# A change to a kernel

A Trainium2 kernel in raw Bass. Each change is traced through the code before it is run; then its result is given, and at the end why.

## The inputs

From the reference program:

~~~python
D_MODEL = 1024
BATCH = 1
SEQ = 256
DEPTH = 2
N_A = DEPTH // 2
N_B = DEPTH - N_A
N_DENSE = (DEPTH + 1) // 2
N_MOE = DEPTH // 2
MEM_LEN = 256
HEAD_DIM = 64
MEM_HEADS = 4
MEM_DIM = MEM_HEADS * HEAD_DIM
MIX_DIM = D_MODEL - MEM_DIM
GLA_HEADS = 4
GLA_DV = MIX_DIM // GLA_HEADS
GLA_DK = GLA_DV // 2
GLA_KDIM = GLA_HEADS * GLA_DK
GLA_GATE_RANK = 16
GLA_GATE_NORM = 16.0
GLA_CHUNK = 64
DIFF_HEADS = MIX_DIM // (2 * HEAD_DIM)
DIFF_VDIM = 2 * HEAD_DIM
Q_BLOCK = 128
ROPE_THETA = 10000.0
FFN_DENSE = 2816
N_EXPERTS = 8
TOP_K = 2
FFN_EXPERT = 3584
MOE_BLOCK = 256
EPS = 1e-6
A_SPLITS = (GLA_KDIM, 2 * GLA_KDIM, 2 * GLA_KDIM + MIX_DIM, 2 * GLA_KDIM + 2 * MIX_DIM,
            2 * GLA_KDIM + 2 * MIX_DIM + GLA_GATE_RANK)
W_IN_A = 2 * GLA_KDIM + 2 * MIX_DIM + GLA_GATE_RANK + MEM_DIM
W_IN_B = MIX_DIM + MEM_DIM
kernel_name = "yoco_gla_diffattn_moe_memory"
_drawn_inputs = setup_inputs
def setup_inputs(seed: int = 0) -> dict:
    key = jax.random.key(seed)
    ks = list(jax.random.split(key, 32))
    it = iter(ks)
    def normal(shape, scale):
        return jax.random.normal(next(it), shape, jnp.float32) * scale
    def w(shape, fan_in):
        return normal(shape, fan_in ** -0.5)
    def gain(shape):
        return 1.0 + normal(shape, 0.02)
    return {
        "x": normal((BATCH, SEQ, D_MODEL), 1.0),
        "mem": normal((BATCH, MEM_LEN, D_MODEL), 1.0),
        "g_mix": gain((DEPTH, D_MODEL)),
        "g_ffn": gain((DEPTH, D_MODEL)),
        "w_mem_kv": w((DEPTH, D_MODEL, 2 * MEM_DIM), D_MODEL),
        "w_out": w((DEPTH, D_MODEL, D_MODEL), D_MODEL),
        "w_in_a": w((N_A, D_MODEL, W_IN_A), D_MODEL),
        "w_gk_up": w((N_A, GLA_GATE_RANK, GLA_KDIM), GLA_GATE_RANK),
        "b_gk": normal((N_A, GLA_KDIM), 0.01),
        "g_gla": gain((N_A, GLA_DV)),
        "g_kv": gain((D_MODEL,)),
        "w_kv": w((D_MODEL, 2 * MIX_DIM), D_MODEL),
        "w_in_b": w((N_B, D_MODEL, W_IN_B), D_MODEL),
        "lambda_q1": normal((N_B, HEAD_DIM), 0.1),
        "lambda_k1": normal((N_B, HEAD_DIM), 0.1),
        "lambda_q2": normal((N_B, HEAD_DIM), 0.1),
        "lambda_k2": normal((N_B, HEAD_DIM), 0.1),
        "g_subln": gain((N_B, DIFF_VDIM)),
        "w_dense_gate": w((N_DENSE, D_MODEL, FFN_DENSE), D_MODEL),
        "w_dense_up": w((N_DENSE, D_MODEL, FFN_DENSE), D_MODEL),
        "w_dense_down": w((N_DENSE, FFN_DENSE, D_MODEL), FFN_DENSE),
        "w_router": w((N_MOE, D_MODEL, N_EXPERTS), D_MODEL),
        "w_exp_gate": w((N_MOE, N_EXPERTS, D_MODEL, FFN_EXPERT), D_MODEL),
        "w_exp_up": w((N_MOE, N_EXPERTS, D_MODEL, FFN_EXPERT), D_MODEL),
        "w_exp_down": w((N_MOE, N_EXPERTS, FFN_EXPERT, D_MODEL), FFN_EXPERT),
        "g_final": gain((D_MODEL,)),
    }
def setup_inputs(seed=0):
    import zlib
    import numpy as np
    out = dict(_drawn_inputs(seed))
    spreads = {}
    factors = {'b_gk': 8.0, 'g_kv': 3.203, 'g_subln': 2.723, 'g_final': 2.809}
    for name, (base, spread) in spreads.items():
        noise = np.random.default_rng([zlib.crc32(name.encode()), seed]).standard_normal(out[name].shape)
        drawn = base * np.exp(spread * noise) if base else spread * noise
        out[name] = __import__('jax').numpy.asarray(drawn.astype(out[name].dtype))
    for name, factor in factors.items():
        out[name] = (out[name] * factor).astype(out[name].dtype)
    return out
~~~

## The kernel

This version passes the check below. Parts that the changes do not touch are left out, as marked.

~~~python
import math
from contextlib import ExitStack
import concourse.bass as bass
from concourse import mybir
F32 = mybir.dt.float32
F32R = mybir.dt.float32r
U32 = mybir.dt.uint32
I32 = mybir.dt.int32
ALU = mybir.AluOpType
ACT = mybir.ActivationFunctionType
AX = mybir.AxisListType
P = 128
D = 1024
S = 256
KT = D // P
TT = S // P
# ... lines 17 to 22 left out
F_DENSE, F_EXP, NE = 2816, 3584, 8
# ... lines 24 to 26 left out
SLOT = 2048
RAW = 7
# ... lines 29 to 32 left out
def prefill_slots(w):
    slots, first = [], {}
    def add(stage, src, k0, kt, n0, n):
# ... lines 36 to 69 left out
STEPS = F_EXP // 512
PER_EXPERT = 6 * STEPS
def trunk(nc, x, mem, g_mix, g_ffn, w_mem_kv, w_out, w_in_a, w_gk_up, b_gk, g_gla, g_kv, w_kv, w_in_b,
          lambda_q1, lambda_k1, lambda_q2, lambda_k2, g_subln, w_dense_gate, w_dense_up, w_dense_down,
          w_router, w_exp_gate, w_exp_up, w_exp_down, g_final, consts, out):
    W = dict(w_mem_kv=w_mem_kv, w_out=w_out, w_in_a=w_in_a, w_kv=w_kv, w_in_b=w_in_b,
             w_dense_gate=w_dense_gate, w_dense_up=w_dense_up, w_dense_down=w_dense_down, w_router=w_router)
# ... lines 77 to 82 stand in the diff
            return ctx.enter_context(nc.sbuf_tensor(name, shape, dt))
        def sem(name):
            return ctx.enter_context(nc.semaphore(name))
        raw = sb("raw", [P, RAW, SLOT])
        ones = sb("ones", [P, P])
        small = sb("small", [P, 136])
        rsc = sb("rsc", [P, 8, TT, NE])
        idx8 = sb("idx8", [P, TT, 8], U32)
        route_gate = sb("route_gate", [P, TT, NE + 1])
        route_rank = sb("route_rank", [P, TT, NE])
        flag = sb("flag", [1, 8], I32)
# ... lines 94 to 96 left out
        xres = sb("xres", [P, TT, D])
        H = sb("H", [P, TT, D])
        gain = sb("gain", [P, D])
# ... lines 100 to 102 left out
        ps = ctx.enter_context(nc.psum_tensor("ps", [P, 8, 512], F32))
# ... lines 104 to 121 left out
        e_wlo = sb("e_wlo", [P, E_SPLIT, SLOT], F32R)
        oh = sb("oh", [P, TT, P])
        ohT = sb("ohT", [P, S], F32R)
# ... lines 125 to 130 stand in the diff
        cos_sin = cst[:, C_ROPE:C_ROPE + 128].rearrange("p (t c d) -> p t c d", t=TT, c=2)
        eps = cst[:, C_EPS:C_EPS + 1]
        ss, rms, rs = small[:, 0:2], small[:, 2:4], small[:, 4:6]
        nmax, rsum = small[:, 8:14], small[:, 20:26]
        rinv = small[:, 128:136]
        lamc = small[:, 32:40]
# ... lines 137 to 142 stand in the diff
        ge, gf, qi, ki = (T[0:GDK, i, :] for i in range(4, 8))
        state = [T[0:GDK, i, 0:3 * GDV].rearrange("p (n v) -> p n v", n=3) for i in (2, 5)]
        kdT = [T[:, i, 576:768].rearrange("p (t n) -> p t n", t=TT) for i in (2, 5)]
# ... lines 146 to 157 left out
        rope_t = [buf[:, 0, :, :].rearrange("p a b -> p (a b)")[:, 0:384] for buf in (kmT, vm)]
        diff_o = flatT[:, 0:1536].rearrange("p (t n) -> p t n", t=TT)
# ... lines 160 to 165 stand in the diff
        ident_in = sem("ident_in")
        const_in = sem("const_in")
# ... lines 168 to 171 left out
        gain_in = sem("gain_in")
        raw_in = [sem(f"raw_in{r}") for r in range(RAW)]
        hi_ready = sem("hi_ready")
        lo_ready = sem("lo_ready")
        slot_used = sem("slot_used")
# ... lines 177 to 232 left out
        gated = sem("gated")
# ... lines 234 to 240 left out
        routed = sem("routed")
        zeroed = sem("zeroed")
        zeros_out = sem("zeros_out")
        rows_ready = sem("rows_ready")
# ... lines 245 to 248 left out
        oh_ready = sem("oh_ready")
        oh_turned = sem("oh_turned")
# ... lines 251 to 255 left out
        e_hr = sem("e_hr")
        e_tr = sem("e_tr")
# ... lines 258 to 263 stand in the diff
        cur_done = sem("cur_done")
        dve_step = sem("dve_step")
# ... lines 266 to 325 left out
        def _(sp):
            with nc.allow_non_contiguous_dma(reason="the identity is a block of the constants"):
                sp.dma_start(ident, consts[:, C_ID:C_ID + P]).then_inc(ident_in, 16)
            sp.dma_start(H[:, 0, :], mem[0, 0:P, :]).then_inc(mem_in[0], 16)
            for s, (src, k0, kt, n0, n) in enumerate(slots):
                if s == 2:
                    sp.dma_start(H[:, 1, :], mem[0, P:2 * P, :]).then_inc(mem_in[1], 16)
                if s == 5:
                    with nc.allow_non_contiguous_dma(reason="the other blocks of the constants"):
                        sp.dma_start(cst[:, C_IOTA:C_N], consts[:, C_IOTA:C_N]).then_inc(const_in, 16)
                    sp.dma_start(xres[:, :, :], x[0].rearrange("(t p) d -> p t d", p=P)).then_inc(x_in, 16)
                if s >= RAW:
                    sp.wait_ge(lo_ready, s - RAW + 1)
                with nc.allow_non_contiguous_dma(reason="router columns"):
                    sp.dma_start(shaped(raw, s % RAW, kt, n),
                                 src.rearrange("(k p) n -> p k n", p=P)[:, k0:k0 + kt, n0:n0 + n])\
                      .then_inc(raw_in[s % RAW], 16)
            def expert_loads(sweep):
                base = NPRE + sweep * NE * PER_EXPERT
                with sp.Fori(0, NE) as e:
                    u = 0
                    for j in range(STEPS + 1):
                        for wgt in ((w_exp_gate, w_exp_up) if j < STEPS else ()):
                            for half in range(2):
                                s = base + u
                                sp.wait_ge(lo_ready, e * PER_EXPERT + s - RAW + 1)
                                sp.dma_start(shaped(raw, s % RAW, 4, 512),
                                             wgt[0, e].rearrange("(k p) n -> p k n", p=P)
                                             [:, 4 * half:4 * half + 4, 512 * j:512 * j + 512])\
                                  .then_inc(raw_in[s % RAW], 16)
                                u += 1
                        if sweep == 0 and j == 5:
                            sp.wait_ge(rows_sent, 16 * 2 * TT)
                            sp.wait_ge(copy_sent, 16 * TT)
                            sp.wait_ge(disp, 2 * e + 2)
                            sp.dma_start(x_rows, routed_rows[P:].rearrange("(e p) d -> e p d", p=P)[e])\
                              .then_inc(x_rows_in, 16)
                        for half in (range(2) if j > 0 else ()):
                            s = base + u
                            sp.wait_ge(lo_ready, e * PER_EXPERT + s - RAW + 1)
                            k0 = 4 * (j - 1) + 2 * half
                            sp.dma_start(shaped(raw, s % RAW, 2, D),
                                         w_exp_down[0, e].rearrange("(k p) n -> p k n", p=P)[:, k0:k0 + 2, :])\
                              .then_inc(raw_in[s % RAW], 16)
                            u += 1
            expert_loads(0)
# ... lines 372 to 378 stand in the diff
            sp.wait_ge(out_ready, 1)
            sp.dma_start(out[0, 0:P, :], H[:, 0, :]).then_inc(out_done, 16)
            for half in range(2):
                hs = slice(512 * half, 512 * half + 512)
                sp.wait_ge(out_ready, 2 + half)
                sp.dma_start(out[0, P:2 * P, hs], H[:, 1, hs]).then_inc(out_done, 16)
            sp.wait_ge(out_done, 16 * 3)
        @block.gpsimd
        def _(pool):
            gains = [g_mix[0:1, :], g_ffn[0:1, :], g_mix[1:2, :], g_kv.rearrange("(a d) -> a d", a=1),
                     g_ffn[1:2, :], g_final.rearrange("(a d) -> a d", a=1)]
            pool.wait_ge(raw_in[4], 16)
            pool.dma_start(gain[:, :], gains[0].to_broadcast([P, D])).then_inc(gain_in, 16)
# ... lines 392 to 394 left out
            pool.dma_start(ggla[:, :], g_gla[0:1, :].to_broadcast([P, GDV])).then_inc(small_in, 16)
            pool.dma_start(gsub[:, :], g_subln[0:1, :].to_broadcast([P, DV])).then_inc(small_in, 16)
            for i, v in enumerate((lambda_q1, lambda_k1, lambda_q2, lambda_k2)):
                pool.dma_start(lam4[:, i, :], v[0:1, :].to_broadcast([P, HEAD_DIM])).then_inc(small_in, 16)
            with nc.allow_non_contiguous_dma(reason="router columns"):
                pool.dma_start(w_r, w_router[0].rearrange("(k p) n -> p k n", p=P)).then_inc(router_in, 16)
            for n, used in zip(range(1, len(gains)), (2, 6, 8, 10, 14)):
                if n == 5:
                    for t in range(TT):
                        pool.wait_ge(rope_turned, t + 1)
# ... lines 405 to 417 stand in the diff
            def link(ins):
                pool_steps[0] += 1
                ins.then_inc(pool_step, 1)
                pool.wait_ge(pool_step, pool_steps[0])
# ... lines 422 to 425 left out
            iota8 = cst[:, C_IOTA:C_IOTA + NE].rearrange("p (o e) -> p o e", o=1).to_broadcast([P, TT, NE])
# ... lines 427 to 431 left out
            link(nc.gpsimd.tensor_tensor(row2, row_of, sel2, ALU.mult))
            rows = rsc[:, 6:8, :, :].rearrange("p c t e -> p (c t) e")
            for n in (4, 2, 1):
                link(nc.gpsimd.tensor_tensor(rows[:, :, 0:n], rows[:, :, 0:n], rows[:, :, n:2 * n], ALU.add))
            nc.gpsimd.tensor_copy(idx8[:, :, 0:2], rsc[:, 6:8, :, 0].rearrange("p c t -> p t c")).then_inc(rows_ready, 1)
            def per_token(column):
                return column.rearrange("p (t o) -> p t o", o=1).to_broadcast([P, TT, NE])
            pool.wait_ge(gate_inverse, 1)
            nc.gpsimd.tensor_tensor(gate1, sel1, per_token(rt[:, 4:6]), ALU.mult)
# ... lines 441 to 453 stand in the diff
        def _(act):
            steps = [0]
            def link(ins):
                steps[0] += 1
                ins.then_inc(act_step, 1)
                act.wait_ge(act_step, steps[0])
            split = [0]
            def split_to(end):
                for s in range(split[0], end):
                    kt, n = slot_shape(s)
                    act.wait_ge(raw_in[s % RAW], 16 * (s // RAW + 1))
                    if s >= SPLIT:
                        act.wait_ge(slot_used, s - SPLIT + 1)
# ... lines 467 to 470 left out
            def turn(tiles=range(TT)):
                n = turns[0]
                for t in tiles:
                    for half in range(2):
                        act.wait_ge(turned, 4 * n + 2 * t + half + 1)
                        nc.scalar.activation(
                            act_hi[:, 4 * half:4 * half + 4, P * t:P * t + P],
                            ps[:, turn_bank(n, t, half), :].rearrange("p (k n) -> p k n", k=4), ACT.Copy).then_inc(turn_hi, 1)
# ... lines 479 to 491 left out
            def proj(after, dst, src, func=ACT.Copy, ahead=3, scale=1.0):
                split_to(after + ahead)
                act.wait_ge(slot_used, after)
# ... lines 495 to 524 left out
            act.wait_ge(slot_used, 4)
            nc.scalar.activation(kmT[:, 0, 0, :], ps[:, 4, 0:S], ACT.Copy)
            nc.scalar.activation(kmT[:, 0, 1, :], ps[:, 3, 0:S], ACT.Copy).then_inc(proj_out, 1)
# ... lines 528 to 536 left out
            nc.scalar.activation(ge.rearrange("p (b n) -> p b n", b=2), ps[0:GDK, 6:8, :], ACT.Copy).then_inc(gk_act, 1)
# ... lines 538 to 545 left out
            def tile_out(done, n, dst, src, func=ACT.Copy):
                act.wait_ge(done, n)
# ... lines 548 to 608 left out
            for i in range(n_ff + 1):
# ... lines 610 to 612 left out
                if i > 0:
# ... lines 614 to 617 left out
                    if i > 2:
                        act.wait_ge(slot_used, base - 3)
                    nc.scalar.activation(f_hi[:, (i - 1) % 2, :, :], (ps[:, 0, :] if i == 1 else f_h)
                                         .rearrange("p (m s) -> p m s", m=2), ACT.Copy).then_inc(ff_hi, 1)
                if i == n_ff - 1:
                    split_to(base + 3)
                if i < n_ff:
                    act.wait_ge(slot_used, base + 1)
# ... lines 626 to 629 left out
            def evacuate(n, t, last_slot, *moves, scale=1.0):
                if t == 0:
                    act.wait_ge(block0_done, n)
                else:
                    act.wait_ge(slot_used, last_slot + 1)
# ... lines 635 to 637 left out
            def rope_evacuate(r):
# ... lines 639 to 643 left out
                if r < 2:
                    qm = ps[:, 2 * r + 1, 256:512]
                    nc.scalar.activation(qmT[lower, :, ts], qm[lower].rearrange("p (m n) -> p m n", m=2), ACT.Copy)
                    nc.scalar.activation(qm_tok[upper, t, :], qm[upper], ACT.Copy)
                    nc.scalar.activation(qT[lower, 0:4, ts], four[lower].rearrange("p (m n) -> p m n", m=4), ACT.Copy)
                    nc.scalar.activation(q_raw[upper, t, 0:512], four[upper], ACT.Copy)
                    nc.scalar.activation(qT[lower, 4:6, ts], two[lower].rearrange("p (m n) -> p m n", m=2), ACT.Copy)
                    nc.scalar.activation(q_raw[upper, t, 512:768], two[upper], ACT.Copy).then_inc(rope_out, 1)
                elif r < 4:
                    nc.scalar.activation(kT[:, 0:4, ts], four.rearrange("p (m n) -> p m n", m=4), ACT.Copy)\
                      .then_inc(rope_out, 1)
# ... lines 655 to 661 stand in the diff
            norm(add_done, (6, 8), tile0=mix_tile0)
            split_to(b + 3)
            turn(range(1, TT))
# ... lines 665 to 729 left out
            def heads_high(part):
# ... lines 731 to 733 left out
                nc.scalar.activation(act_hi[:, 3 * part + 2, :], one, ACT.Copy).then_inc(heads_hi, 1)
# ... lines 735 to 763 left out
            for t in range(TT):
                nc.scalar.activation(H[:, t, :], H[:, t, :], ACT.Copy, scale=rs[:, t:t + 1]).then_inc(h_scaled, 1)
            def choice_exp():
                prime(ACT.Exp)
                act.wait_ge(top_d, 1)
                nc.scalar.activation(rt[:, 2:4], rt[:, 0:2], ACT.Exp).then_inc(top_e, 1)
                prime(ACT.Silu, primed2)
            def gathered(sweep, e, halves=range(2)):
                for half in halves:
                    act.wait_ge(disp, sweep * 2 * NE + 2 * e + half + 1)
                    nc.scalar.activation(xg_hi[:, 4 * half:4 * half + 4, :],
                                         ps[:, 1 + 2 * half, :].rearrange("p (k n) -> p k n", k=4), ACT.Copy)\
# ... lines 776 to 783 stand in the diff
                def split_slots(e, u0, n):
                    for s in range(base + u0, base + u0 + n):
                        act.wait_ge(raw_in[s % RAW], e * (16 * PER_EXPERT // RAW) + 16 * (s // RAW + 1))
                        act.wait_ge(slot_used, e * PER_EXPERT + s - E_SPLIT + 1)
                        nc.scalar.activation(e_whi[:, (s - NPRE) % E_SPLIT, :], raw[:, s % RAW, :], ACT.Copy)\
                          .then_inc(hi_ready, 1)
                def hidden(e, j):
                    act.wait_ge(e_tr, (e + done) * STEPS + j + 1)
                    nc.scalar.activation(h_hi[j % 2], ps[:, 4, :].rearrange("p (m n) -> p m n", m=4), ACT.Copy)\
                      .then_inc(e_hi, 1)
# ... lines 794 to 806 stand in the diff
                        split_slots(e, gate_end(j + 1) - 2, 2)
                    if not last:
                        split_slots(e, PER_EXPERT, 1)
                    hidden(e, STEPS - 1)
                    if not last:
                        split_slots(e, PER_EXPERT + 1, 1)
                        gathered(sweep, e + 1)
                split_slots(0, 0, 1)
                if sweep == 0:
                    choice_exp()
                gathered(sweep, 0, range(0, 1))
                split_slots(0, 1, 1)
                gathered(sweep, 0, range(1, 2))
                with act.Fori(0, NE - 1) as e:
                    expert(e, False)
                expert(NE - 1, True)
            act.wait_ge(slot_used, NPRE)
            experts(0)
# ... lines 825 to 834 stand in the diff
                else:
                    act.wait_ge(slot_used, NE * PER_EXPERT + NPRE)
                nc.scalar.activation(y_hi[:, 512 * n:512 * n + 512], ps[:, 5 + n, :], ACT.Copy).then_inc(last_yo, 1)
# ... lines 838 to 840 left out
        def _(dve):
            steps = [0]
            def link(ins):
                steps[0] += 1
                ins.then_inc(dve_step, 1)
                dve.wait_ge(dve_step, steps[0])
            split = [0]
            def split_to(end):
                for s in range(split[0], end):
                    kt, n = slot_shape(s)
                    dve.wait_ge(hi_ready, s + 1)
                    nc.vector.tensor_tensor(w_lo[:, s % SPLIT, 0:kt * n], raw[:, s % RAW, 0:kt * n],
                                            w_hi[:, s % SPLIT, 0:kt * n].bitcast(F32), ALU.subtract)\
                      .then_inc(lo_ready, 1)
# ... lines 855 to 867 left out
            def norm(signal, streams, new=True, sums=None, tile0=None):
                n = norms[0]
                for t in range(TT):
# ... lines 871 to 874 left out
                    if t == 0:
                        dve.wait_ge(gain_in, 16 * (n + 1))
# ... lines 877 to 879 left out
                    nc.vector.scalar_tensor_tensor(out=H[:, t, :], in0=xres[:, t, :], scalar=rs[:, t:t + 1],
                                                   in1=gain[:, :], op0=ALU.mult, op1=ALU.mult).then_inc(signal, 1)
                norms[0] += 1
            def residual(t, half, bank):
                xs = xres[:, t, 512 * half:512 * half + 512]
                nc.vector.tensor_tensor(xs, xs, ps[:, bank, :], ALU.add).then_inc(add_done, 1)
# ... lines 886 to 934 left out
            nc.vector.tensor_reduce(lamc[:, 0:2], lam4[:, 0:3:2, :], AX.X, ALU.add).then_inc(lam_v, 1)
            dve.wait_ge(gk_act, 4)
            link(nc.vector.scalar_tensor_tensor(out=ge, in0=ge, scalar=0.0, in1=gf, op0=ALU.min, op1=ALU.subtract))
            nc.vector.tensor_tensor_scan(gb, ki, ge, 0.0, ALU.mult, ALU.add).then_inc(gk_vec, 1)
# ... lines 939 to 967 left out
            nc.vector.tensor_tensor(ki, gk_, gf, ALU.mult).then_inc(gk_vec, 1)
# ... lines 969 to 973 left out
            nc.vector.tensor_tensor(gk_, gk_, gf, ALU.mult).then_inc(gk_vec, 1)
# ... lines 975 to 1038 left out
            dve.wait_ge(slot_used, first["dense"] - 2)
            residual(1, 0, 7)
            split_to(first["dense"] + 1)
            def out_a_sums(t):
                if t == 0:
                    dve.wait_ge(tile0_done, 1)
                else:
                    dve.wait_ge(slot_used, first["dense"])
# ... lines 1047 to 1055 left out
            for i in range(n_ff + 1):
# ... lines 1057 to 1065 left out
                if i < n_ff:
                    dve.wait_ge(ff_silu, i + 1)
                    dve.wait_ge(slot_used, base + 2)
                    if i > 0:
                        dve.wait_ge(ff_lo, i)
                    nc.vector.tensor_tensor(f_h, f_gate, ps[:, 2 + i % 2, :], ALU.mult).then_inc(ff_h, 1)
            b, k, o = first["in_b"], first["kv"], first["out_b"]
            def dense_sums(t):
                if t == 0:
                    dve.wait_ge(tile0_done, 2)
                else:
                    dve.wait_ge(slot_used, b)
# ... lines 1078 to 1181 left out
            def out_b_sums(t, then=None):
                if t == 0:
                    dve.wait_ge(tile0_done, 3)
                else:
                    dve.wait_ge(slot_used, o + 4)
# ... lines 1187 to 1190 left out
            def gained(t, half):
                hs = slice(512 * half, 512 * half + 512)
                dve.wait_ge(add_done, 8 + 2 * t + half + 1)
                nc.vector.tensor_tensor(H[:, t, hs], xres[:, t, hs], gain[:, hs], ALU.mult).then_inc(h_ready, 1)
# ... lines 1195 to 1200 left out
            lg = rt[:, 8:24].rearrange("p (t e) -> p t e", t=TT)
            def choose(t):
                dve.wait_ge(logits_out, t + 1)
                link(nc.vector.tensor_scalar(lg[:, t, :], ps[:, 6 + t, 0:NE], rs[:, t:t + 1], None, ALU.mult))
                link(nc.vector.max(top8[:, t, :], lg[:, t, :]))
                link(nc.vector.max_index(idx8[:, t, :], top8[:, t, :], lg[:, t, :]))
                link(nc.vector.tensor_copy(fidx[:, t, 0:2], idx8[:, t, 0:2]))
                link(nc.vector.tensor_scalar(sel1[:, t, :], cst[:, C_IOTA:C_IOTA + NE], fidx[:, t, 0:1], None, ALU.is_equal))
# ... lines 1209 to 1216 stand in the diff
            gained(0, 0)
            gained(0, 1)
# ... lines 1219 to 1226 left out
            nc.vector.tensor_tensor(rt[:, 0:2], top8[:, :, 1], top8[:, :, 0], ALU.subtract).then_inc(top_d, 1)
# ... lines 1228 to 1236 left out
            for t in range(TT):
                nc.vector.tensor_scalar(oh[:, t, :], cst[:, C_IOTA:C_IOTA + P], route_rank[:, t, 0:1], None,
                                        ALU.is_equal).then_inc(oh_ready, 1)
            nc.vector.memset(rt[:, 30:31], 0.0).then_inc(ranked, 1)
            def choice_inverse():
                dve.wait_ge(top_e, 1)
                link(nc.vector.tensor_scalar(rt[:, 4:6], rt[:, 2:4], 1.0, None, ALU.add))
                nc.vector.reciprocal(rt[:, 4:6], rt[:, 4:6]).then_inc(gate_inverse, 1)
                dve.wait_ge(totals, 1)
                link(nc.vector.tensor_reduce(rt[:, 24:25], ps[:, 4, 0:NE], AX.X, ALU.max))
                nc.vector.tensor_copy(flag[0:1, 0:1], rt[0:1, 24:25]).then_inc(routed, 1)
            def one_hot(sweep):
                for t in range(TT):
                    nc.vector.tensor_scalar(oh[:, t, :], cst[:, C_IOTA + P * sweep:C_IOTA + P * sweep + P],
                                            cur_rank[:, t:t + 1], None, ALU.is_equal).then_inc(oh_ready, 1)
            def gathered(sweep, e, halves=range(2)):
                for half in halves:
                    dve.wait_ge(xg_h, sweep * 2 * NE + 2 * e + half + 1)
                    nc.vector.tensor_tensor(xg_lo[:, 4 * half:4 * half + 4, :],
                                            ps[:, 1 + 2 * half, :].rearrange("p (k n) -> p k n", k=4),
                                            xg_hi[:, 4 * half:4 * half + 4, :].bitcast(F32), ALU.subtract)\
# ... lines 1258 to 1273 stand in the diff
                                                       op0=ALU.mult, op1=ALU.add).then_inc(e_add, 1)
                def split_slots(e, u0, n):
                    for s in range(base + u0, base + u0 + n):
                        dve.wait_ge(hi_ready, e * PER_EXPERT + s + 1)
                        r = (s - NPRE) % E_SPLIT
                        nc.vector.tensor_tensor(e_wlo[:, r, :], raw[:, s % RAW, :],
                                                e_whi[:, r, :].bitcast(F32), ALU.subtract).then_inc(lo_ready, 1)
                def remainder_y(i):
                    for n in range(2):
                        ns = slice(512 * n, 512 * n + 512)
                        dve.wait_ge(e_yo, 2 * (i + sweep * (NE + 1)) + n + 1)
                        nc.vector.tensor_tensor(y_lo[:, ns], ps[:, 5 + n, :], y_hi[:, ns].bitcast(F32), ALU.subtract)\
                          .then_inc(e_ylo, 1)
                def hidden(e, j):
                    dve.wait_ge(e_hi, (e + done) * STEPS + j + 1)
                    nc.vector.tensor_tensor(h_lo[j % 2], ps[:, 4, :].rearrange("p (m n) -> p m n", m=4),
                                            h_hi[j % 2].bitcast(F32), ALU.subtract).then_inc(e_lo, 1)
                def column(table, e):
                    return table[:, :, e:e + 1] if isinstance(e, int) else table[:, :, bass.ds(e, 1)]
# ... lines 1293 to 1304 stand in the diff
                            one_hot(sweep)
# ... lines 1306 to 1320 stand in the diff
                    if not last:
                        split_slots(e, PER_EXPERT + 1, 1)
                        gathered(sweep, e + 1)
                if sweep == 0:
                    split_slots(0, 0, 1)
                    gathered(sweep, 0, range(0, 1))
                    split_slots(0, 1, 1)
                    gathered(sweep, 0, range(1, 2))
                    choice_inverse()
                else:
                    first_one_hot()
                    split_slots(0, 0, 2)
                    gathered(sweep, 0)
# ... lines 1334 to 1352 stand in the diff
                dve.wait_ge(last_yo, n + 1)
                nc.vector.tensor_tensor(y_lo[:, ns], ps[:, 5 + n, :], y_hi[:, ns].bitcast(F32), ALU.subtract)\
                  .then_inc(last_ylo, 1)
            dve.wait_ge(last_gate, 1)
            for n in range(2):
                for t in range(TT):
                    dve.wait_ge(last_comb, 2 * n + t + 1)
                    xs = xres[:, t, 512 * n:512 * n + 512]
                    nc.vector.scalar_tensor_tensor(out=xs, in0=ps[:, LAST_BANKS[2 * t + n], :], scalar=cur_gate[:, t:t + 1],
                                                   in1=xs, op0=ALU.mult, op1=ALU.add).then_inc(last_add, 1)
            dve.wait_ge(gain_in, 16 * (norms[0] + 1))
            for t in range(TT):
                dve.wait_ge(rms_ready, TT * 4 + t + 1)
                link(nc.vector.reciprocal(rs[:, t:t + 1], rms[:, t:t + 1]))
                for hs in ((slice(0, D),) if t == 0 else (slice(0, 512), slice(512, D))):
                    nc.vector.scalar_tensor_tensor(out=H[:, t, hs], in0=xres[:, t, hs], scalar=rs[:, t:t + 1],
                                                   in1=gain[:, hs], op0=ALU.mult, op1=ALU.mult).then_inc(out_ready, 1)
        @block.tensor
        def _(pe):
# ... lines 1372 to 1376 left out
            def take():
# ... lines 1378 to 1380 left out
                pe.wait_ge(lo_ready, s + 1)
# ... lines 1382 to 1407 left out
            def mark(ins):
                ins.then_inc(slot_used, 1)
# ... lines 1410 to 1500 left out
            def half_block(held, bank, t, i, turn_no, first_tile=block0_done):
# ... lines 1502 to 1510 left out
                if t == TT - 1:
                    ins.then_inc(slot_used, 1)
                elif i == 1:
                    ins.then_inc(first_tile, 1)
            def narrow_block(held, reg, t):
# ... lines 1516 to 1521 left out
                if t == TT - 1:
                    ins.then_inc(slot_used, 1)
# ... lines 1524 to 1657 left out
            def dense_down(i, t, held):
                hi, lo = held
                c, ts = i % 2, slice(P * t, P * t + P)
                for m in range(2):
                    for n in range(2):
                        ns = slice(512 * n, 512 * n + 512)
# ... lines 1664 to 1682 left out
            last = [take()]
# ... lines 1684 to 1686 left out
            dense_down(n_ff - 1, 0, last[1]).then_inc(tile0_done, 1)
# ... lines 1688 to 1764 left out
            def out_product(k, t, w, kk):
                hi, lo = w
                for n in range(2):
                    ns = slice(512 * n, 512 * n + 512)
# ... lines 1769 to 1772 left out
            def memory_out(t, w):
                for kk in range(2):
                    ins = out_product(6 + kk, t, w, kk)
                if t == TT - 1:
                    ins.then_inc(slot_used, 1)
# ... lines 1778 to 1864 left out
                                                   start=(t == 0), stop=(t == TT - 1))
                    ins.then_inc(disp, 1)
# ... lines 1867 to 1887 stand in the diff
                def slot(e, u, kt, n):
                    pe.wait_ge(lo_ready, e * PER_EXPERT + base + u + 1)
                    return shaped(e_whi, u % E_SPLIT, kt, n), shaped(e_wlo, u % E_SPLIT, kt, n)
                def product(e, u0, bank, first=False):
                    for half in range(2):
                        hi, lo = slot(e, u0 + half, 4, 512)
                        if first:
                            pe.wait_ge(xg_l, 2 * (e + done) + half + 1)
# ... lines 1896 to 1899 left out
                        ins.then_inc(slot_used, 1)
# ... lines 1901 to 1907 left out
                def turn_hidden(e, j):
                    pe.wait_ge(e_hr, (e + done) * STEPS + j + 1)
# ... lines 1910 to 1912 left out
                def down(e, j, u0, parts=range(2)):
                    pe.wait_ge(e_lo, (e + done) * STEPS + j + 1)
                    for half in parts:
                        hi, lo = slot(e, u0 + half, 2, D)
                        for m in range(2):
                            f = 2 * half + m
                            for n in range(2):
                                ns = slice(512 * n, 512 * n + 512)
                                ins = three(ps[:, 5 + n, :], h_hi[j % 2][:, f, :], h_lo[j % 2][:, f, :], hi[:, m, ns],
                                            lo[:, m, ns], j == 0 and f == 0, j == STEPS - 1 and f == 3)
                        ins.then_inc(slot_used, 1)
                def last_slot(e, j, u):
                    hi, lo = slot(e, u, 2, D)
                    for n in range(2):
                        for m in range(2):
                            f = 2 + m
                            ns = slice(512 * n, 512 * n + 512)
                            ins = three(ps[:, 5 + n, :], h_hi[j % 2][:, f, :], h_lo[j % 2][:, f, :], hi[:, m, ns],
                                        lo[:, m, ns], False, m == 1)
                        if n == 0:
                            ins.then_inc(last_down, 1)
# ... lines 1934 to 1956 stand in the diff
                    down(e, STEPS - 2, gate_end(STEPS - 1) + 2, range(1, 2))
                    if not last and sweep == 0:
                        turn_rows(e)
                    elif not last:
                        pe.wait_ge(oh_ready, 2 * e + n_oh + 4)
                        gather(oh)
                    down(e, STEPS - 1, PER_EXPERT - 2, range(1) if last else range(2))
                    if last:
                        last_slot(e, STEPS - 1, PER_EXPERT - 1)
# ... lines 1966 to 1968 left out
                return scatter
            scatter = experts(0)
# ... lines 1971 to 1977 stand in the diff
                ns = slice(512 * n, 512 * n + 512)
                for t in range(TT):
                    dst, sel = ps[:, LAST_BANKS[2 * t + n], :], ohT[:, P * t:P * t + P]
                    nc.tensor.matmul(dst, sel, y_hi[:, ns], start=True, stop=False)
                    nc.tensor.matmul(dst, sel, y_lo[:, ns], start=False, stop=True).then_inc(last_comb, 1)
# ... lines 1983 to 2020 left out
~~~

## The check

Each version is built for the chip and then run in the instruction-level simulator with its race detector on. The run must end, and the outputs must be finite and agree with the reference within bounds. A version can fail by a data race, a semaphore race, a deadlock, NaN or inf, wrong values, a read of memory that it has not written, or a refusal by the build. The simulator fills memory that was never written with NaN and refuses most reads of bytes that still belong to an earlier tile.

## Change 1, to the kernel above

~~~diff
--- before.py
+++ after.py
@@ -77,6 +77,7 @@
     slots, first = prefill_slots(W)
     NPRE = first["experts"]
     routed_rows = nc.dram_tensor("routed_rows", ((NE + 1) * P, D), F32).ap()
+    y_rows = nc.dram_tensor("y_rows", (NE * P, D), F32).ap()
     normed_rows = nc.dram_tensor("normed_rows", (S, D), F32).ap()
     with ExitStack() as ctx:
         def sb(name, shape, dt=F32):
@@ -125,6 +126,7 @@
         e_h = sb("e_h", [P, 512])
         y_hi = sb("y_hi", [P, D], F32R)
         y_lo = sb("y_lo", [P, D], F32R)
+        y_tok = gain[:, :]
         xg_hi, xg_lo = act_hi[:, :, 0:P], act_lo[:, :, 0:P]
         h_hi, h_lo = ([buf[:, 4 * i:4 * i + 4, P:S] for i in range(2)] for buf in (act_hi, act_lo))
         ident = cst[:, C_ID:C_ID + P]
@@ -137,6 +139,7 @@
         hss, hrms, hrs = small[:, 40:52], small[:, 52:64], small[:, 64:76]
         blend = small[:, 120:123]
         primed, primed2 = small[0:1, 26:27], small[0:1, 27:28]
+        y_mark = small[0:1, 28:29]
         cur_rank, cur_gate = small[:, 76:78], small[:, 78:80]
         rt = small[:, 80:120]
         gq, gk_, gb, gd = (T[0:GDK, i, :] for i in range(4))
@@ -160,6 +163,8 @@
         diff_sq = flatT[:, 1536:3072].rearrange("p (t n) -> p t n", t=TT)
         top8, fidx, msk, sel1, sel2, row_of, row1, row2 = (rsc[:, i, :, :] for i in range(8))
         gate1, gate2 = top8, fidx
+        y_idx = idx8[:, :, 2:4]
+        y_back = [raw[:, (NPRE + NE * PER_EXPERT + t) % RAW, :].rearrange("p (c d) -> p c d", c=2) for t in range(TT)]
         zeros = T[:, 7, :]
         x_rows = H[:, 0, :]
         route_x = flatT[:, 6144:8192].rearrange("p (k n) -> p k n", k=KT)
@@ -258,6 +263,11 @@
         e_hi = sem("e_hi")
         e_lo = sem("e_lo")
         e_yo = sem("e_yo")
+        y_free = sem("y_free")
+        y_sent = sem("y_sent")
+        y_in = sem("y_in")
+        y_added = sem("y_added")
+        y_idx_ready = sem("y_idx_ready")
         e_ylo = sem("e_ylo")
         e_comb = sem("e_comb")
         e_add = sem("e_add")
@@ -372,7 +382,8 @@
             sp.wait_ge(routed, 1)
             over = sp.value_load(flag[0:1, 0:1], min_val=0, max_val=S)
             with sp.If(over > P):
-                sp.wait_ge(e_add, 4 * (NE + 1))
+                sp.wait_ge(e_add, 4)
+                sp.wait_ge(y_added, 2 * TT)
                 for t in range(TT):
                     sp.dma_start(H[:, t, :], normed_rows[P * t:P * t + P, :]).then_inc(copy_back, 16)
                 expert_loads(1)
@@ -405,13 +416,18 @@
                         nc.gpsimd.memset(qm_tok[0:HEAD_DIM, t, :], 0.0).then_inc(q_zero, 1)
                         nc.gpsimd.memset(q_raw[0:HEAD_DIM, t, :], 0.0).then_inc(q_zero, 1)
                 pool.wait_ge(h_ready, used)
-                pool.dma_start(gain[:, :], gains[n].to_broadcast([P, D])).then_inc(gain_in, 16)
+                if n < 5:
+                    pool.dma_start(gain[:, :], gains[n].to_broadcast([P, D])).then_inc(gain_in, 16)
                 if n == 2:
                     nc.gpsimd.memset(zeros, 0.0).then_inc(zeroed, 1)
                     pool.wait_ge(zeroed, 1)
                     for e in range(NE + 1):
                         pool.dma_start(routed_rows[P * e:P * e + P, :], zeros).then_inc(zeros_out, 16)
-                    pool.wait_ge(zeros_out, 16 * (NE + 1))
+                    pool.dma_start(y_rows[P * (NE - 1):P * NE, :], zeros).then_inc(zeros_out, 16)
+                    for i in range(2):
+                        nc.gpsimd.memset(y_mark, 0.0).then_inc(y_free, 1)
+                        pool.wait_ge(y_free, i + 1)
+                    pool.wait_ge(zeros_out, 16 * (NE + 2))
                     nc.gpsimd.memset(qT[HEAD_DIM:P, :, :], 0.0).then_inc(q_zero, 1)
                     nc.gpsimd.memset(qmT[HEAD_DIM:P, :, :], 0.0).then_inc(q_zero, 1)
             pool_steps = [0]
@@ -441,13 +457,30 @@
             link(nc.gpsimd.tensor_tensor(rt[:, 6:8], rt[:, 2:4], rt[:, 4:6], ALU.mult))
             link(nc.gpsimd.tensor_tensor(gate2, sel2, per_token(rt[:, 6:8]), ALU.mult))
             nc.gpsimd.tensor_tensor(route_gate[:, :, 1:NE + 1], gate1, gate2, ALU.add).then_inc(gated, 1)
-            pool.wait_ge(zeros_out, 16 * (NE + 1))
+            pool.wait_ge(zeros_out, 16 * (NE + 2))
             pool.wait_ge(rows_ready, 1)
             for t in range(TT):
                 for c in range(2):
                     pool.indirect_dma_start(routed_rows[0:NE * P, :],
                                             bass.IndirectOffsetOnAxis(ap=idx8[:, t, c:c + 1], axis=0), H[:, t, :], None,
                                             bounds_check=NE * P - 1, oob_is_err=False).then_inc(rows_sent, 16)
+            pool.wait_ge(rows_ready, 1)
+            link(nc.gpsimd.tensor_scalar(rows[:, :, 0:1], rows[:, :, 0:1], NE * P - 1.0, None, ALU.min))
+            nc.gpsimd.tensor_copy(y_idx, rsc[:, 6:8, :, 0].rearrange("p c t -> p t c")).then_inc(y_idx_ready, 1)
+            for i in range(NE - 1):
+                pool.wait_ge(e_yo, 2 * (i + 2))
+                pool.dma_start(y_rows[P * i:P * i + P, :], y_tok).then_inc(y_sent, 16)
+                pool.wait_ge(y_sent, 16 * (i + 1))
+                pool.wait_ge(y_free, i + 2)
+                nc.gpsimd.memset(y_mark, 0.0).then_inc(y_free, 1)
+            pool.dma_start(gain[:, :], gains[-1].to_broadcast([P, D])).then_inc(gain_in, 16)
+            pool.wait_ge(y_idx_ready, 1)
+            for t in range(TT):
+                pool.wait_ge(lo_ready, NPRE + NE * PER_EXPERT - RAW + t + 1)
+                for c in range(2):
+                    pool.indirect_dma_start(y_back[t][:, c, :], None, y_rows[:, :],
+                                            bass.IndirectOffsetOnAxis(ap=y_idx[:, t, c:c + 1], axis=0),
+                                            bounds_check=NE * P - 1, oob_is_err=True).then_inc(y_in, 16)
         N_IN_A = 4 + 13
         N_SMALL = 16 * 8
         @block.scalar
@@ -655,7 +688,7 @@
                 else:
                     nc.scalar.activation(kT[:, 4:6, :], four.rearrange("p (m n) -> p m n", m=2), ACT.Copy)\
                       .then_inc(rope_out, 1)
-            act.wait_ge(zeros_out, 16 * (NE + 1))
+            act.wait_ge(zeros_out, 16 * (NE + 2))
             def mix_tile0():
                 split_to(b + 2)
                 turn(range(0, 1))
@@ -776,8 +809,15 @@
                       .then_inc(xg_h, 1)
             def evacuate_y(i, sweep=0):
                 act.wait_ge(slot_used, (i + sweep * NE) * PER_EXPERT + NPRE)
-                nc.scalar.activation(y_hi[:, 0:512], ps[:, 5, :], ACT.Copy).then_inc(e_yo, 1)
-                nc.scalar.activation(y_hi[:, 512:1024], ps[:, 6, :], ACT.Copy).then_inc(e_yo, 1)
+                for n in range(2):
+                    ns = slice(512 * n, 512 * n + 512)
+                    nc.scalar.activation(y_hi[:, ns], ps[:, 5 + n, :], ACT.Copy).then_inc(e_yo, 1)
+            def evacuate_rows(i):
+                act.wait_ge(slot_used, i * PER_EXPERT + NPRE)
+                act.wait_ge(y_free, i + 1)
+                for n in range(2):
+                    ns = slice(512 * n, 512 * n + 512)
+                    nc.scalar.activation(y_tok[:, ns], ps[:, 5 + n, :], ACT.Copy).then_inc(e_yo, 1)
             def experts(sweep):
                 done = sweep * NE
                 base = NPRE + done * PER_EXPERT
@@ -794,13 +834,15 @@
                 def expert(e, last):
                     for j in range(STEPS):
                         split_slots(e, gate_end(j), 2)
-                        if j == 0:
+                        if j == 0 and sweep == 0:
+                            evacuate_rows(e)
+                        elif j == 0:
                             evacuate_y(e, sweep)
                         else:
                             split_slots(e, gate_end(j) + 2, 2)
                             hidden(e, j - 1)
-                        if j == 2:
-                            act.wait_ge(oh_turned, e + done + 1)
+                        if j == 2 and (sweep or last):
+                            act.wait_ge(oh_turned, e + 2 if sweep else 1)
                             nc.scalar.activation(ohT[:, :], ps[:, 7, 0:256], ACT.Copy).then_inc(ohT_ready, 1)
                         act.wait_ge(slot_used, e * PER_EXPERT + base + gate_end(j))
                         nc.scalar.activation(e_h[:, :], ps[:, j % 2, :], ACT.Silu).then_inc(e_silu, 1)
@@ -825,10 +867,12 @@
             act.wait_ge(routed, 1)
             over = act.value_load(flag[0:1, 0:1], min_val=0, max_val=S)
             with act.If(over > P):
+                act.wait_ge(y_sent, 16 * (NE - 1))
                 evacuate_y(NE)
                 experts(1)
                 act.wait_ge(slot_used, 2 * NE * PER_EXPERT + NPRE)
             prime(ACT.Sqrt)
+            act.wait_ge(y_sent, 16 * (NE - 1))
             for n in range(2):
                 if n == 0:
                     act.wait_ge(last_down, 1)
@@ -1209,8 +1253,7 @@
                 nc.vector.scalar_tensor_tensor(out=msk[:, t, :], in0=cst[:, C_IOTA:C_IOTA + NE], scalar=fidx[:, t, 1:2],
                                                in1=sel1[:, t, :], op0=ALU.is_equal, op1=ALU.add).then_inc(chosen, 1)
             nc.vector.memset(route_gate[:, :, :], 0.0)
-            nc.vector.memset(flag[:, :], 0)
-            link(nc.vector.memset(ohT[:, :].bitcast(F32), 0.0))
+            link(nc.vector.memset(flag[:, :], 0))
             out_b_sums(0)
             dve.wait_ge(gain_in, 16 * (norms[0] + 1))
             norms[0] += 1
@@ -1258,16 +1301,16 @@
                       .then_inc(xg_l, 1)
             def experts(sweep):
                 done = sweep * NE
-                cd = 2 * NE if sweep else -1
+                cd = 2
                 def first_one_hot():
                     nc.vector.tensor_copy(cur_rank.rearrange("p (t o) -> p t o", o=1), route_rank[:, :, 0:1])\
                       .then_inc(cur_done, 1)
                     dve.wait_ge(cur_done, cd + 1)
                     one_hot(sweep)
                 base = NPRE + done * PER_EXPERT
-                def add_tile(i, t):
+                def add_tile(order, t):
                     for n in (2 * t, 2 * t + 1):
-                        dve.wait_ge(e_comb, (i + sweep * (NE + 1)) * 4 + n + 1)
+                        dve.wait_ge(e_comb, order * 4 + n + 1)
                         xs = xres[:, t, 512 * (n % 2):512 * (n % 2) + 512]
                         nc.vector.scalar_tensor_tensor(out=xs, in0=ps[:, SCATTER_BANKS[n], :],
                                                        scalar=cur_gate[:, t:t + 1], in1=xs,
@@ -1293,12 +1336,16 @@
                 def expert(e, last):
                     for j in range(STEPS):
                         split_slots(e, gate_end(j), 2)
-                        if j == 0:
+                        if j == 0 and sweep:
                             remainder_y(e)
-                            dve.wait_ge(gated, 1)
                             nc.vector.tensor_copy(cur_gate.rearrange("p (t o) -> p t o", o=1),
                                                   column(route_gate, e)).then_inc(cur_done, 1)
-                        if j == 3 and not last:
+                        if j == 0 and sweep == 0 and last:
+                            nc.vector.tensor_copy(cur_rank.rearrange("p (t o) -> p t o", o=1),
+                                                  route_rank[:, :, NE - 1:NE]).then_inc(cur_done, 1)
+                            dve.wait_ge(cur_done, 1)
+                            one_hot(0)
+                        if j == 3 and sweep and not last:
                             nc.vector.tensor_copy(cur_rank.rearrange("p (t o) -> p t o", o=1),
                                                   column(route_rank, e + 1)).then_inc(cur_done, 1)
                             dve.wait_ge(cur_done, 2 * e + cd + 3)
@@ -1306,15 +1353,15 @@
                         if j > 0:
                             split_slots(e, gate_end(j) + 2, 2)
                             hidden(e, j - 1)
-                        if j == 1:
-                            add_tile(e, 1)
+                        if j == 1 and sweep:
+                            add_tile(e + 1, 1)
                         split_slots(e, gate_end(j + 1) - 2, 2)
                         dve.wait_ge(e_silu, (e + done) * STEPS + j + 1)
                         dve.wait_ge(slot_used, e * PER_EXPERT + base + gate_end(j) + 2)
                         nc.vector.tensor_tensor(e_h[:, :], e_h[:, :], ps[:, 2 + j % 2, :], ALU.mult).then_inc(e_hr, 1)
-                        if j == 0:
+                        if j == 0 and sweep:
                             dve.wait_ge(cur_done, 2 * e + cd + 2)
-                            add_tile(e, 0)
+                            add_tile(e + 1, 0)
                     if not last:
                         split_slots(e, PER_EXPERT, 1)
                     hidden(e, STEPS - 1)
@@ -1334,19 +1381,28 @@
                 with dve.Fori(0, NE - 1) as e:
                     expert(e, False)
                 expert(NE - 1, True)
-                return cd, remainder_y, add_tile
-            cd, remainder_y, add_tile = experts(0)
+                return remainder_y, add_tile
+            remainder_y, add_tile = experts(0)
+            dve.wait_ge(gated, 1)
+            for t in range(TT):
+                for c in range(2):
+                    dve.wait_ge(y_in, 32 * t + 16 * c + 16)
+                    if c:
+                        dve.wait_ge(y_added, 2 * t + 1)
+                    nc.vector.scalar_tensor_tensor(out=xres[:, t, :], in0=y_back[t][:, c, :],
+                                                   scalar=rt[:, 4 + 2 * c + t:5 + 2 * c + t], in1=xres[:, t, :],
+                                                   op0=ALU.mult, op1=ALU.add).then_inc(y_added, 1)
             dve.wait_ge(routed, 1)
             over = dve.value_load(flag[0:1, 0:1], min_val=0, max_val=S)
             last_gates = cur_gate.rearrange("p (t o) -> p t o", o=1)
             with dve.If(over > P):
                 remainder_y(NE)
                 nc.vector.tensor_copy(last_gates, route_gate[:, :, NE:NE + 1]).then_inc(cur_done, 1)
-                dve.wait_ge(cur_done, cd + 2 * NE + 1)
+                dve.wait_ge(cur_done, 2)
                 for t in range(TT):
-                    add_tile(NE, t)
+                    add_tile(0, t)
                 experts(1)
-                dve.wait_ge(e_add, 4 * (2 * NE + 1))
+                dve.wait_ge(e_add, 4 * (NE + 1))
             nc.vector.tensor_copy(last_gates, route_gate[:, :, NE:NE + 1]).then_inc(last_gate, 1)
             for n in range(2):
                 ns = slice(512 * n, 512 * n + 512)
@@ -1867,21 +1923,21 @@
             def experts(sweep):
                 done = sweep * NE
                 base = NPRE + done * PER_EXPERT
-                n_oh = sweep * 2 * NE
+                n_oh = 4
                 if sweep:
                     pe.wait_ge(oh_ready, n_oh + 2)
-                    pe.wait_ge(e_add, 4 * (NE + 1))
+                    pe.wait_ge(e_add, 4)
                     pe.wait_ge(copy_back, 16 * TT)
                     gather(oh)
                 else:
                     pe.wait_ge(h_scaled, TT)
                     gather(oh, oh_ready)
-                def scatter(i, t):
+                def scatter(order, t):
                     for n in range(2):
                         if t == 0:
-                            pe.wait_ge(e_ylo, 2 * (i + sweep * (NE + 1)) + n + 1)
+                            pe.wait_ge(e_ylo, 2 * order + n + 1)
                         elif n == 1:
-                            pe.wait_ge(e_add, 4 * (i + sweep * (NE + 1)) + 2)
+                            pe.wait_ge(e_add, 4 * order + 2)
                         dst, sel, ns = ps[:, SCATTER_BANKS[2 * t + n], :], ohT[:, P * t:P * t + P], slice(512 * n, 512 * n + 512)
                         nc.tensor.matmul(dst, sel, y_hi[:, ns], start=True, stop=False)
                         nc.tensor.matmul(dst, sel, y_lo[:, ns], start=False, stop=True).then_inc(e_comb, 1)
@@ -1934,23 +1990,24 @@
                     ins.then_inc(slot_used, 1)
                 def expert(e, last):
                     for j in range(STEPS):
-                        if j == 2:
-                            pe.wait_ge(e_add, (e + sweep * (NE + 1)) * 4 + 4)
+                        if j == 2 and sweep:
+                            pe.wait_ge(e_add, (e + 1) * 4 + 4)
                         product(e, gate_end(j) - 2, ps[:, j % 2, :], j == 0)
                         if j > 0:
                             turn_hidden(e, j - 1)
-                        if j == 1:
-                            scatter(e, 1)
-                        if j == 2:
-                            pe.wait_ge(oh_ready, 2 * e + n_oh + 2)
+                        if j == 1 and sweep:
+                            scatter(e + 1, 1)
+                        if j == 2 and (sweep or last):
+                            pe.wait_ge(oh_ready, 2 * e + n_oh + 2 if sweep else 4)
                             for t in range(TT):
                                 ins = nc.tensor.transpose(ps[:, 7, P * t:P * t + P], oh[:, t, :], ident)
                             ins.then_inc(oh_turned, 1)
                         product(e, gate_end(j), ps[:, 2 + j % 2, :])
-                        if j == 0:
-                            if sweep == 0:
-                                pe.wait_ge(routed, 1)
-                            scatter(e, 0)
+                        if j == 0 and sweep:
+                            scatter(e + 1, 0)
+                        elif j == 0:
+                            pe.wait_ge(routed, 1)
+                            pe.wait_ge(e_yo, 2 * e + 2)
                         else:
                             down(e, j - 1, gate_end(j) + 2, range(2) if j < STEPS - 1 else range(1))
                     turn_hidden(e, STEPS - 1)
@@ -1971,7 +2028,7 @@
             over = pe.value_load(flag[0:1, 0:1], min_val=0, max_val=S)
             with pe.If(over > P):
                 for t in range(TT):
-                    scatter(NE, t)
+                    scatter(0, t)
                 experts(1)
             for n in range(2):
                 pe.wait_ge(last_ylo, n + 1)
~~~

### Trace

1. Hunks in order.
 - Hunk 1: DRAM `y_rows`, 1024 x 1024 F32.
 - Hunk 2: `y_tok` names the `gain` buffer.
 - Hunk 3: `y_mark` is `small[0:1, 28:29]`.
 - Hunk 4: `y_idx` is `idx8[:, :, 2:4]`; `y_back` is two `raw` slots.
 - Hunk 5: semaphores `y_free`, `y_sent`, `y_in`, `y_added`, `y_idx_ready`.
 - Hunk 6, SP: waits before the second sweep.
 - Hunk 7, Pool: last gain load moved, one more zero DMA, two `y_mark` memsets, `zeros_out` total 16*(NE+2).
 - Hunk 8, Pool: clamped indices, seven row stores, gain load, four indirect gathers into `y_back`.
 - Hunks 9 to 12, ACT: `zeros_out` total, `evacuate_rows` from banks 5 and 6 into `y_tok`, `ohT` only for the last expert or sweep 1, `y_sent` waits.
 - Hunks 13 to 17, DVE: no `ohT` memset, `cd = 2`, scatter adds only in sweep 1, four gathered adds into `xres`, new `cur_done` and `e_add` totals.
 - Hunks 18 to 20, PE: `n_oh = 4`, `scatter(order, t)`, transposes into bank 7 only for the last expert or sweep 1, a wait on `e_yo`.

2. Does `y_free` gate `y_tok` correctly? Pool raises it to 1 and 2 early, with a wait between the memsets. `evacuate_rows(0)` needs 1 and `evacuate_rows(1)` needs 2. Pool trip i=0 waits `e_yo >= 4`, which is the end of `evacuate_rows(1)`, holding expert 0. It stores rows 0..127, waits `y_sent >= 16`, and raises `y_free` to 3. `evacuate_rows(2)` needs 3. Middle trip i=3: `e_yo >= 10`, `y_sent >= 64`, `y_free` goes to 6, and `evacuate_rows(5)` needs 6. Last trip i=6: `e_yo >= 16` is `evacuate_rows(7)`, holding expert 6. No overwrite during a store and no cycle.

3. Can `evacuate_rows(0)` overwrite the gain of the FFN norm while `gained` reads it? ACT first scales H, which `gained` writes, and then waits `slot_used >= NPRE`. The wait inside the H scaling part is left out. PE's gather waits `h_scaled`, and nothing printed contradicts the order. The last gain load comes after `y_sent >= 112`, hence after all reads of `y_tok`. It is the sixth increment of 16 on `gain_in`, so DVE's count is unchanged.

4. Are banks 5 and 6 protected? PE waits `e_yo >= 2*e + 2` at j=0, before `down(e, 0, ...)` starts in j=1. For e=0 that is 2, and for e=7 it is 16. ACT's evacuation needs `slot_used` at the end of the previous expert, already reached. This closes.

5. Are all gathered rows written? Experts 0 to 6 store 896 rows. The block of expert 7 is zeroed by `y_rows[P * (NE - 1):P * NE, :]`, counted by `zeros_out` 16*10. A dropped token's row is clamped by `ALU.min` to 1023, a zero row. Expert 7's own contribution comes through `ohT` and the last combine, with gate column NE. Nothing is counted twice.

6. The clamp writes `rsc[:, 6:8, :, 0]` in place. Its earlier reader increments `rows_ready`, and Pool waits for that first. `link` waits before `y_idx` is copied, and `y_idx_ready` is waited before the gathers. Columns 2:4 are disjoint from the 0:2 used by the pending scatters. The gates `rt[:, 4:6]` and `rt[:, 6:8]` give index 4+2c+t, the right choice and tile, and DVE waits `gated`.

7. Are the `raw` slots free? 8*42 = 336 is a multiple of 7, so the slot is (NPRE+t)%7. Its last sweep-0 tenant is slot number NPRE+336-7+t, and Pool waits `lo_ready` one above that. DVE's subtraction follows ACT's copy through `hi_ready`. Sweep 1 loads wait `y_added >= 4`. This closes.

8. One-hot and counter checks. Sweep 0 uses `oh_ready` 2 and then 4; sweep 1 begins at 6, matching `n_oh + 2`, and expert e needs 2e+6. `cur_done` is 1 at the last expert, 2 in the branch, 3 at `first_one_hot` (cd+1), then 2e+4 and 2e+5, which match. `evacuate_y(NE)` raises `e_yo` to 17 and 18, as `remainder_y(NE)` expects. `e_ylo` and `e_comb` start at 0 with order 0. The removed `ohT` memset leaves no early reader, since the first scatter or combine follows ACT's copy.

9. Does the shared semaphore `y_in` identify which gather landed? Pool issues for t=0:
 `pool.indirect_dma_start(y_back[t][:, c, :], ...).then_inc(y_in, 16)` for c=0 and c=1, with nothing between them. For t=1 only `lo_ready` is waited, so neither t=0 gather need have completed. Up to four DMAs are in flight on one semaphore. DVE waits `dve.wait_ge(y_in, 32 * t + 16 * c + 16)`: 16, 32, 48, 64. The Trainium skill's DMA page says that 16 engines finish independently and each posts +1, and that when two DMAs in flight share a semaphore, a wait for the first multiple can be met by early completions of the second. The value 16 may be, for example, ten from c=0 and six from c=1. The reads at 16, 32 and 48 are then not ordered after their own gathers. Only 64 is unambiguous.

10. Does another wait rescue it? `y_added >= 2*t+1` orders DVE against itself. `gated`, `routed` and `lo_ready` all precede the gathers. Pool's queue gives no completion order: the same page says that two DMAs through one engine are not ordered. Other groups here wait either for the total (`zeros_out`, `rows_sent`, `out_done`) or for one DMA at a time (`y_sent`, after each store; `mem_in`, one per tile). So `y_in` stays open.

11. Remaining places. The `xres` update for c=1 waits for c=0 through `y_added`. The last combine's reads follow through `last_ylo`, PE and `last_comb`. ACT's `y_sent >= 112` is reached before the final `y_hi`. No cycle: Pool's gathers need only `lo_ready` values that DVE reaches in its expert loop, before it waits on `y_in`.

12. Weighing: data flow and counts hold, and the one fault found is in the partial waits on `y_in`. It lies on the unconditional path and does not depend on routing. It is a wait that different increments can meet, and the unordered read of `y_back` is its consequence. Forecast: a semaphore race at `y_in >= 16`. What remains uncertain is whether the detector treats gathers of one queue as ordered.

Verdict before the run: it fails with a semaphore race (chance of passing: 24 in 100).

### Result

The version failed with a semaphore race.

~~~text
SemaphoreRace: DVE (I-3614) waits for semaphore $204 y_in >= 16, which can be met by Pool (I-923) (incremented it to 16) and also by Pool (I-933) (incremented it to 64): on hardware the wait may pass after either.
~~~

## Trying a fix

Step 9 found this fault: DVE (I-3614) is its wait at `y_in >= 16`, Pool (I-923) the first gather that raises the count to 16, and Pool (I-933) the fourth that raises it to 64. The same slip stands at 32 and 48; waiting for the total cures all.

~~~diff
--- before.py
+++ after.py
@@ -1385,7 +1385,7 @@
             remainder_y, add_tile = experts(0)
             dve.wait_ge(gated, 1)
+            dve.wait_ge(y_in, 16 * 2 * TT)
             for t in range(TT):
                 for c in range(2):
-                    dve.wait_ge(y_in, 32 * t + 16 * c + 16)
                     if c:
                         dve.wait_ge(y_added, 2 * t + 1)
~~~

Four gathers raise `y_in` by 16 each, so 64 can be reached only when all have landed, and all four reads of `y_back` follow. No deadlock should arise: both of Pool's `lo_ready` counts are reached in the expert loop before this wait, and no gather waits for `y_added`. No semaphore is added. The main risk is a second fault that the first report hid, in the one-hot counts or the overflow branch. Chance of passing: 83 in 100.

The patched version passed the check.

The run confirms that the wait for 64 closes the race and that no other fault shows in the simulator; the patched version was not run on a chip. The patch cures the fault with more order than the adds need: those of tile 0 now wait for the gathers of tile 1 too, so that overlap is given up. A count for each tile, waited in full, would keep it at the cost of another semaphore.

## Why change 1 failed

The rule comes from the Trainium skill's DMA page: each of the 16 engines posts its own +1 for a DMA that Pool issues, so with several such DMAs in flight on one semaphore only the full sum shows that the data landed.

Before the change these adds read PSUM and waited on `e_comb`, raised by PE's matmuls, so no DMA's landing was involved.

A chip could be harmed too: the DMA page reports stale partitions from this pattern. Here DVE could add stale `raw` contents into `xres` (not run).

The trace in hindsight. Step 9 decided it, and step 10 rightly found no other wait that orders the gathers.

One clause is false. Step 11 says "Pool's gathers need only `lo_ready` values". They also wait on `y_idx_ready`, and Pool first passes waits on `e_yo`, `y_sent` and `y_free` in the row loop. Step 2's counts meet the loop's waits.

Step 3 rested on a left-out wait, and step 5's account of a dropped token's row on a left-out computation of `row_of`. The result settles step 12's doubt for this wait: the detector does not take the increments of these gathers on `y_in` as ordered, although they are of one queue. The pass of the patched version also shows no deadlock or wrong value on the paths that the run took, in the simulator. The messages do not show whether the branch `over > P` was entered, so the pass does not by itself vouch for the counts of sweep 1.

To carry over. When a change issues several DMAs on one semaphore without waiting between them, check that each consumer waits for the full sum of everything that can be in flight on it. A wait for a partial multiple does not identify which DMA landed, unless the increments that it leaves out are ordered after that wait or after the increments that it counts. Separate semaphores, each waited in full, also remove the doubt.
